# A change to a kernel

A Trainium2 kernel in Tile. Each change is traced through the code before it is run; then its result is given, and at the end why.

## The inputs

From the reference program:

~~~python
D_MODEL = 1024
BATCH = 1
SEQ = 512
DEPTH = 2
CHUNK = 64
PLE_DIM = 256
NORM_EPS = 1e-6
N_EVEN = (DEPTH + 1) // 2
N_ODD = DEPTH // 2
A_HEADS = 8
A_HEAD_DIM = 64
A_KV_DIM = 64
A_WIDTH = A_HEADS * A_HEAD_DIM
IDX_HEADS = 4
IDX_DIM = 64
TOPK_MAX = 256
B_HEADS = 8
B_HEAD_DIM = 64
B_WIDTH = B_HEADS * B_HEAD_DIM
DECAY_LORA = 64
AAA_LORA = 64
GATE_LORA = 128
RWKV_GN_EPS = 64e-5
A_COLS = (A_WIDTH, A_KV_DIM, A_KV_DIM, IDX_HEADS * IDX_DIM, IDX_DIM, IDX_HEADS)
B_COLS = (B_WIDTH, B_WIDTH, B_WIDTH, DECAY_LORA, AAA_LORA, GATE_LORA)
A_TOTAL = sum(A_COLS)
B_TOTAL = sum(B_COLS)
MIX_WIDTH = A_WIDTH + B_WIDTH
C_INNER = 2 * D_MODEL
C_HEADS = 4
C_HEAD_DIM = C_INNER // C_HEADS
C_CONV = 4
C_QKV_BLOCK = 4
C_GN_EPS = 1e-5
FFN_HIDDEN = -(-(8 * D_MODEL) // (3 * 256)) * 256
kernel_name = "hybrid_dsa_rwkv7_mlstm_trunk"
~~~

The reference program's inputs, by name, type and shape:

~~~text
x: float32 [1, 512, 1024]
p: float32 [2, 1, 512, 256]
mix_norm: float32 [2, 1024]
a_q_gain: float32 [1, 64]
a_k_gain: float32 [1, 64]
w_in_e: float32 [1, 1024, 2756]
b_mu: float32 [1, 1792]
b_w0: float32 [1, 512]
b_w2: float32 [1, 64, 512]
b_a0: float32 [1, 512]
b_a2: float32 [1, 64, 512]
b_g2: float32 [1, 128, 512]
b_k_k: float32 [1, 512]
b_k_a: float32 [1, 512]
b_r_k: float32 [1, 8, 64]
b_gn_g: float32 [1, 512]
b_gn_b: float32 [1, 512]
w_out_e: float32 [1, 1024, 1024]
c_w_up: float32 [1, 1024, 4096]
c_conv_w: float32 [1, 4, 1, 2048]
c_conv_b: float32 [1, 2048]
c_wq: float32 [1, 512, 4, 4]
c_wk: float32 [1, 512, 4, 4]
c_wv: float32 [1, 512, 4, 4]
c_w_if: float32 [1, 6144, 8]
c_b_i: float32 [1, 4]
c_b_f: float32 [1, 4]
c_mh_g: float32 [1, 2048]
c_skip: float32 [1, 2048]
c_w_down: float32 [1, 2048, 1024]
ffn_norm: float32 [2, 1024]
ffn_w_gate: float32 [2, 1024, 2816]
ffn_w_up: float32 [2, 1024, 2816]
ffn_w_down: float32 [2, 2816, 1024]
ple_w: float32 [2, 256, 1024]
ple_norm: float32 [2, 1024]
ple_w_gate: float32 [2, 1024, 1024]
~~~

## The kernel

This version passes the check below. Parts that the changes do not touch are left out, as marked.

~~~python
from collections import deque
from contextlib import ExitStack, contextmanager
import numpy as np
import concourse.bass as bass
import concourse.tile as tile
from concourse import mybir
F32 = mybir.dt.float32
F32R = mybir.dt.float32r
I32 = mybir.dt.int32
AF = mybir.ActivationFunctionType
OP = mybir.AluOpType
AX = mybir.AxisListType
PSUM = bass.MemoryType.PSUM
DRAM = bass.MemoryType.DRAM
P = 128
S = 512
# ... lines 17 to 22 left out
NT = S // P
# ... lines 24 to 28 left out
VECS = [("mix_norm0", 8), ("mix_norm1", 8), ("ffn_norm0", 8), ("ffn_norm1", 8),
        ("ple_norm0", 8), ("ple_norm1", 8), ("mu", 14), ("w0", 4), ("a0", 4), ("kk", 4), ("ka", 4),
        ("rk", 4), ("gng", 4), ("gnb", 4), ("qg", 1), ("kg", 1), ("cw", 64), ("cb", 16), ("mhg", 16), ("skip", 16)]
# ... lines 32 to 37 left out
def tl(c, n=P):
    return slice(c * n, (c + 1) * n)
class Trunk:
    def __init__(self, ctx, tc, a):
# ... lines 42 to 47 left out
        self.dram = pool("scratch", 1, space=DRAM)
        self.slots = deque()
        self.slot_of = {}
        self.kept = self.due = self.xhi = None
        self.xd = self.dram.tile([KD, P, S], F32, name="xd")
        self.ped = self.dram.tile([KD, P, S], F32, name="ped")
        self.more(pool("arena", 1), SLOTS)
        self.first_rows()
    def more(self, pool, n):
        self.slots.extend((pool, f"{pool.name}{i}") for i in range(n))
    def take(self, name="t", dt=F32):
        slot = self.slots.popleft()
        t = slot[0].tile([P, S], dt, name=name, tag=slot[1], bufs=1)
        self.slot_of[id(t)] = t, slot
        return t
    def takes(self, n, name="t", dt=F32):
        return [self.take(name, dt) for _ in range(n)]
    def pair(self, name):
        return self.takes(2, name, F32R)
    def give(self, *tiles):
        if self.kept is not None:
            self.kept.extend(tiles)
            return
        for t in tiles:
            self.slots.append(self.slot_of.pop(id(t))[1])
    def first_rows(self):
        self.vecs = self.cpool.tile([P, NV], F32, name="vecs")
        self.nc.sync.dma_start(self.vecs, self.a["vecs"])
    def constants(self):
        nc, cp = self.nc, self.cpool
        self.ones = cp.tile([P, P], F32, name="ones")
        nc.vector.memset(self.ones, 1.0)
        def tri(m, op):
            nc.gpsimd.affine_select(out=m, in_=self.ones, compare_op=op, fill=0.0, base=0,
# ... lines 82 to 100 stand in the diff
        self.heads = lambda j: hsel[:, j]
        nc.gpsimd.memset(hsel, 0.0)
        self.hblk = cp.tile([P, P], F32, name="hblk")
        nc.gpsimd.memset(self.hblk, 0.0)
        for b in range(2):
            for j in range(4):
                nc.gpsimd.memset(hsel[64 * b:64 * b + 64, j, 2 * j + b:2 * j + b + 1], 1.0)
            nc.gpsimd.memset(self.hblk[64 * b:64 * b + 64, 64 * b:64 * b + 64], 1.0)
        self.center = cp.tile([P, P], F32, name="center")
        nc.vector.scalar_tensor_tensor(self.center, self.hblk, -1.0 / 64, self.ident, op0=OP.mult, op1=OP.add)
        self.causal = cp.tile([P, 2 * P], F32, name="causal")
        nc.gpsimd.memset(self.causal[:, :P], 0.0)
        nc.gpsimd.affine_select(out=self.causal[:, P:], in_=self.ones, compare_op=OP.is_ge, fill=0.0, base=0,
                                pattern=[[1, P]], channel_multiplier=-1)
        own = cp.tile([P, 19], F32, name="own")
        self.ka1, self.mu1, self.qkg = own[:, 0:4], own[:, 4:18], own[:, 18:19]
        nc.vector.tensor_scalar(self.ka1, self.vec("ka", 0, 4), -1.0, 1.0, op0=OP.mult, op1=OP.add)
        nc.vector.tensor_scalar(self.mu1, self.vec("mu", 0, 14), -1.0, 1.0, op0=OP.mult, op1=OP.add)
        nc.vector.tensor_tensor(self.qkg, self.vec("qg"), self.vec("kg"), op=OP.mult)
    def vec(self, name, i=0, n=1):
        c = VCOL[name] + i
        return self.vecs[:, c:c + n]
    def aux(self, name="aux"):
        return self.paux.tile([P, S], F32, name=name, tag="aux", bufs=self.naux)
    def bank(self, name):
        return self.pmm.tile([P, S], F32, name=name, tag="mm", bufs=self.nmm)
    @contextmanager
    def later(self, by):
        p = self.tc.cur_priority
        self.tc.cur_priority = p + by
        yield
        self.tc.cur_priority = p
    def weights(self, src, n):
        nc = self.nc
        raw = self.wraw.tile([P, n], F32, name="wraw", tag="wraw")
        nc.sync.dma_start(raw, src)
        hi = self.wsp.tile([P, n], F32R, name="whi", tag="whi")
        lo = self.wsp.tile([P, n], F32R, name="wlo", tag="wlo")
        nc.scalar.copy(hi, raw)
        self.wlo_engine.tensor_tensor(lo, raw, hi.bitcast(F32), op=OP.subtract)
        return hi, lo
    def split(self, hi, lo, src):
        self.nc.scalar.copy(hi, src)
# ... lines 144 to 148 left out
    def stack(self, st, src, half):
        a, b = (slice(64 * i, 64 * i + 64) for i in (half, 1 - half))
        self.nc.scalar.copy(st[a], src[a])
# ... lines 152 to 155 left out
    def project(self, src, xhi, xlo, m=P, cols=None):
        nc = self.nc
        n = len(xhi)
        outs, runs = [], {}
        for run in cols or [slice(0, S)]:
# ... lines 161 to 173 left out
        if xhi is self.xhi and self.due:
# ... lines 175 to 177 left out
    def rsqrt(self, v, n, name):
# ... lines 179 to 186 left out
        for _ in range(3):
# ... lines 188 to 203 left out
    def sums(self, groups, sel, ps=None):
        nc = self.nc
        ps = self.aux("sums") if ps is None else ps
        for i in range(len(groups[0])):
            for g, tiles in enumerate(groups):
                self.quarter(ps, g, sel(i), tiles[i], i == 0, i == len(tiles) - 1)
        return self.turned(ps)
    def quarter(self, ps, g, left, right, start, stop):
        self.nc.tensor.matmul(ps[32 * g:32 * g + 32, :P], left, right, start=start, stop=stop,
                              tile_position=(0, 32 * g))
    def turned(self, ps):
        nc = self.nc
        rows = self.sm.tile([P, P], F32, name="rows", tag="rows")
        nc.scalar.copy(rows, ps[:, :P])
        nc.tensor.transpose(ps[:, P:2 * P], rows, self.ident)
        return ps[:, P:2 * P].rearrange("p (g n) -> p g n", n=32)
    def spread(self, v, copy=None):
# ... lines 221 to 223 left out
        (copy or nc.vector.tensor_copy)(e.rearrange("p (c n k) -> p c n k", c=NT, n=n),
                                        v.unsqueeze(3).to_broadcast([P, NT, n, P // n]))
        ps = self.aux("spread")
# ... lines 227 to 235 left out
    def norm_split(self, m, gain):
        nc = self.nc
        g = self.vec(gain, m)
        hi, lo = self.pair("x")
# ... lines 240 to 243 left out
    def norm_square(self, m):
        nc = self.nc
        if m == 0:
            nc.scalar.activation(self.acc, self.x[m], AF.Square)
        else:
            sq = self.take()
            nc.scalar.activation(sq, self.x[m], AF.Square)
            nc.gpsimd.tensor_tensor(self.acc, self.acc, sq, op=OP.add)
            self.give(sq)
# ... lines 253 to 256 left out
    def norm_rms(self, acc, ps=None):
        nc = self.nc
        ps = self.sums([[acc[:, tl(c)]] for c in range(NT)], lambda i: self.ones[:, :32], ps)
# ... lines 260 to 262 left out
        pb = self.spread(r.unsqueeze(2))
        self.rstd = self.take()
        nc.scalar.copy(self.rstd, pb)
# ... lines 266 to 268 left out
    def load_x(self, src=None):
        self.x = self.takes(KD)
        for m in range(KD):
            self.nc.sync.dma_start(self.x[m], (self.a["x"] if src is None else src)[m])
    def even(self):
        nc, a = self.nc, self.a
        with ExitStack() as ctx:
            self.rp = ctx.enter_context(self.tc.tile_pool(name="even", bufs=1))
            four = lambda name: self.rp.tile([P, 4, S], F32, name=name)
            self.Rt, self.bonus, self.gate = four("Rt"), four("bonus"), four("gate")
# ... lines 279 to 296 left out
    def first(self):
        nc, a = self.nc, self.a
        runs = [(a["w_ikw"], 68), (a["w_in"][14], P), (a["w_in"][15], P)]
        self.norm_begin()
        self.x = self.takes(KD)
        raws = {}
        def load_w(i, half):
            src, m = runs[i]
            raw = raws[i, half] = self.take()
            nc.sync.dma_start(raw[:, :4 * m], src[:, 4 * m * half:4 * m * half + 4 * m])
# ... lines 307 to 312 left out
        outs = [self.aux("mm") for _ in runs]
        for k in range(KD):
            self.norm_split(k, "mix_norm0")
            for i, (_, m) in enumerate(runs):
                half, c = divmod(k, 4)
                if c == 0:
                    raw = raws[i, half]
                    n = 4 * m
                    raws[i, half] = hi, lo = self.pair("w")
                    nc.scalar.copy(hi[:, :n], raw[:, :n])
                    nc.vector.tensor_tensor(lo[:, :n], raw[:, :n], hi[:, :n].bitcast(F32), op=OP.subtract)
                    self.give(raw)
                hi, lo = raws[i, half]
# ... lines 326 to 330 left out
        for hl in raws.values():
# ... lines 332 to 335 left out
        self.norm_rms(self.acc, self.ppo.tile([P, S], F32, name="ss", tag="po", bufs=1))
        self.give(*self.x)
        tiles = []
        for (_, m), ps in zip(runs, outs):
# ... lines 340 to 342 left out
    def taken(self, i, m=P, src=None):
        o = self.take()
        ps = self.project(self.a["w_in"][i] if src is None else src, self.xhi, self.xlo, m)
# ... lines 346 to 354 left out
    def in_proj(self, ikw, *iq):
        nc, a = self.nc, self.a
        lora = self.takes(2)
# ... lines 358 to 366 left out
        sg, av = self.takes(4), self.takes(4)
        sigmoids = []
        for j in range(4):
            ps = self.aux("decay")
            nc.tensor.matmul(ps, lora[0][:, tl(j)], wa, start=True, stop=True)
            sigmoids.append(nc.scalar.activation(sg[j], ps, AF.Sigmoid, bias=self.vec("w0", j)))
            ps = self.aux("a")
# ... lines 374 to 381 left out
        inv = self.takes(4)
# ... lines 383 to 385 left out
        with self.tc.issue_after(last.ins):
            for j in range(4):
                nc.scalar.activation(inv[j], sg[j], AF.Exp, scale=EXP_HALF)
                nc.scalar.activation(dec[j], sg[j], AF.Exp, scale=-EXP_HALF)
                nc.scalar.copy(self.PL[:, :, j], dec[j].rearrange("p (n t) -> p n t", t=64)[:, :, 63])
        self.give(self.reset)
        self.KK, self.Bt, self.Kt = [], [], []
        def key(j, ks):
            d3 = dec[j].rearrange("p (n t) -> p n t", t=64)
            sq = self.take()
            nc.scalar.activation(sq, ks, AF.Square, scale=self.vec("kk", j))
            ps = self.sums([[sq[:, tl(c)]] for c in range(NT)], self.heads)
            self.give(sq)
            v = self.sm.tile([P, 8], F32, name="kkv", tag="kkv")
            nc.vector.tensor_scalar(v.rearrange("p (c n) -> p c n", n=2), ps[:, :, :2], 1e-24, None, op0=OP.max)
            pb = self.spread(self.rsqrt_act(v, 8, "rk").rearrange("p (c n) -> p c n", c=NT), nc.scalar.copy)
            kk, bt, kt = self.takes(3)
            self.KK.append(kk)
            self.Bt.append(bt)
            self.Kt.append(kt)
            nc.gpsimd.tensor_tensor(bt, av[j], inv[j], op=OP.mult)
# ... lines 407 to 412 left out
            nc.gpsimd.tensor_tensor(kt, av[j], inv[j], op=OP.mult)
# ... lines 414 to 418 left out
        self.give(*inv)
# ... lines 420 to 433 left out
        for j in range(4):
            rs = self.shifted(j)
            nc.gpsimd.tensor_tensor(self.Rt[:, j], rs, dec[j], op=OP.mult)
            nc.vector.scalar_tensor_tensor(self.bonus[:, j], rs, self.vec("rk", j), av[j], op0=OP.mult, op1=OP.mult)
# ... lines 438 to 442 left out
        for j in range(4):
            gp = self.aux("gate")
            nc.tensor.matmul(gp, g2[:, tl(j)], xg, start=True, stop=True)
            bp = self.aux("bonus")
            bo, gate = self.bonus[:, j], self.gate[:, j]
            nc.tensor.matmul(bp, self.hblk, bo, start=True, stop=True)
            nc.vector.tensor_tensor(bo, bp, vs[j], op=OP.mult)
            nc.scalar.copy(gate, gp)
            nc.vector.scalar_tensor_tensor(bo, bo, self.vec("gnb", j), gate, op0=OP.add, op1=OP.mult)
            nc.scalar.mul(gate, gate, self.vec("gng", j))
        self.give(xg, g2)
        self.V = []
        for c in range(NT):
            ps = self.aux("vtok")
            for j in range(4):
                nc.tensor.matmul(ps[:, tl(j)], vs[j][:, tl(c)], self.center, start=True, stop=True)
            self.V.append(self.take())
            nc.scalar.copy(self.V[c], ps)
# ... lines 461 to 463 left out
    def scores(self):
        nc = self.nc
        iwt = self.rp.tile([P, NT, 4], F32, name="iwt")
        for c in range(1, NT):
            pt = self.aux("pt")
# ... lines 469 to 474 left out
        ik = self.pair("ik")
        for hp in (0, 64):
            nc.scalar.copy(ik[0][hp:hp + 64], self.ikw[0:64])
# ... lines 478 to 480 left out
        for c in range(1, NT):
# ... lines 482 to 484 left out
            for h in range(4):
                ps = self.aux("logit")
# ... lines 487 to 497 left out
    def choose(self, c, i):
# ... lines 499 to 504 left out
        else:
            nc.vector.tensor_scalar(acc, acc, -2.9e38, MASKED, op0=OP.is_gt, op1=OP.mult)
    def rms_heads(self, tiles, name):
        nc = self.nc
        n = 2 * len(tiles)
        sqs = self.takes(len(tiles))
        for sq, t in zip(sqs, tiles):
            nc.scalar.activation(sq, t, AF.Square)
        ps = self.sums([[sq[:, tl(c)] for sq in sqs] for c in range(NT)], self.heads)
# ... lines 514 to 518 left out
    def keys_in(self):
        nc = self.nc
        kv = self.taken(16)
        rk = self.rms_heads([kv], "rkk")
        yield
        k2, self.vt = self.takes(2)
        vt = self.vt
        nc.scalar.copy(k2[0:64], kv[0:64])
        nc.scalar.copy(k2[64:128], kv[0:64])
        pb = self.spread(rk[:, :, 0:1])
        nc.vector.scalar_tensor_tensor(k2, pb, self.qkg, k2, op0=OP.mult, op1=OP.mult)
        self.k2 = self.pair("k2")
        self.split(*self.k2, k2)
        self.give(k2)
        for c in range(NT):
            pt = self.aux("pt")
            nc.tensor.transpose(pt[:, :P], kv[:, tl(c)], self.ident)
            nc.scalar.copy(vt[:, 64 * c:64 * c + 64], pt[:, 64:128])
        self.give(kv)
    def attend(self):
# ... lines 539 to 542 left out
        yield
        self.ya = [self.pair("ya") for _ in range(4)]
        halves = [slice(0, 64), slice(64, 128)]
        po = {}
        def probs(n, c):
            return [self.big[n % 3][:, S * hp:S * hp + P * (c + 1)] for hp in range(2)]
        def score(n, c, j):
# ... lines 550 to 555 left out
            for hp, pr in enumerate(probs(n, c)):
                s = st[:, tl(hp)]
                self.stack(s, self.q[j][:, tl(c)], hp)
                if ps is None or c > 1:
# ... lines 560 to 567 left out
            for hp, pr in enumerate(probs(n, c)):
                nc.scalar.activation(pr, pr, AF.Exp, scale=rq[:, hp:hp + 1], bias=mx[:, hp:hp + 1],
                                     accum_out=rs[:, hp:hp + 1])
            nc.vector.reciprocal(rs, rs)
            for hp, pr in enumerate(probs(n, c)):
                nc.vector.tensor_scalar(pr, pr, rs[:, hp:hp + 1], None, op0=OP.mult)
        turned = {}
        def turn(n, c, j):
            w = P * (c + 1)
            turned[n] = []
            pt = None
            for hp, pr in enumerate(probs(n, c)):
                o = 256 * hp if c < 2 else 0
                if pt is None or c > 1:
                    pt, pT = self.bank("pt"), self.take()
                for s in range(c + 1):
                    nc.tensor.transpose(pt[:, o + P * s:o + P * s + P], pr[:, tl(s)], self.ident)
                nc.scalar.copy(pT[:, o:o + w], pt[:, o:o + w])
                turned[n].append((pT, o))
        def values(n, c, j):
            if j == 0:
                po[c] = self.ppo.tile([P, S], F32, name="po", tag="po", bufs=1)
            pts = turned.pop(n)
            for s in range(c + 1):
                for r, (pT, o) in zip(halves, pts):
                    nc.tensor.matmul(po[c][r, tl(j)], self.vt[:, 64 * s:64 * s + 64], pT[:, o + P * s:o + P * s + P],
                                     start=s == 0, stop=s == c)
            self.give(pts[0][0])
            if c > 1:
                self.give(pts[1][0])
            if j == 3:
                for i, (hi, lo) in enumerate(self.ya):
                    self.split(hi[:, tl(c)], lo[:, tl(c)], po[c][:, tl(i)])
        todo = [(n, *divmod(n, 4)) for n in range(16)]
        for n in range(16 + 3):
            for f, lag in ((score, 0), (turn, 2), (values, 3)):
                if 0 <= n - lag < 16:
# ... lines 605 to 619 stand in the diff
        nc = self.nc
# ... lines 621 to 628 stand in the diff
                nc.sync.dma_start(ab[p0:p0 + 8].rearrange("h (s t) -> s h t", t=32),
                                  r3[32 * b:32 * b + 32, :, 32 * (b % 2):32 * (b % 2) + 32])
        nc.sync.dma_start(self.big[1][:, :1024], ab)
    def solve(self):
        nc = self.nc
        two = lambda t: t[:, :1056].rearrange("p (e r) -> p e r", r=528)[:, :, :512].rearrange(
            "p e (s t) -> p e s t", t=32)[:, :, :, :16]
        x, u, w = two(self.big[0]), two(self.big[1]), self.big[2]
        nc.gpsimd.memset(self.big[0][:, :1056], 0.0)
        nc.gpsimd.memset(self.big[0][:, :1024:33], 1.0)
        for s in range(14, -1, -1):
            n = 15 - s
            w4 = w[:, :2 * n * n].rearrange("p (e c t) -> p e c t", e=2, t=n)
            nc.vector.tensor_tensor(w4, x[:, :, s + 1:, s + 1:],
                                    u[:, :, s, s + 1:].unsqueeze(2).to_broadcast([P, 2, n, n]), op=OP.mult)
            last = nc.vector.tensor_reduce(x[:, :, s + 1:, s], w4, axis=AX.X, op=OP.add, negate=True)
        tb = self.dram.tile([P, 32 * 32], F32, name="tb")
        nc.sync.dma_start(tb, self.big[0][:, :1024])
        self.invt = self.takes(2, "invt")
        for i, t in enumerate(self.invt):
            for b in range(4):
# ... lines 650 to 657 stand in the diff
        d, dt = self.take("d"), self.invt[two]
        raw = [self.raws[2 * two + i].rearrange("s (h t) -> s h t", t=64) for i in range(2)]
        nc.vector.transpose(d, dt)
        f = self.take()
        ps = self.aux("half")
        for n in range(16):
            for b in range(4):
                r, o = slice(32 * b, 32 * b + 16), 32 * (b % 2)
                nc.tensor.matmul(ps[32 * b:32 * b + 32, tl(n, 32)], raw[n // 8][r, n % 8, o:o + 32], dt[r, tl(n, 32)],
                                 start=True, stop=True, tile_position=(32 * b, 32 * b))
        nc.scalar.activation(f, ps, AF.Identity, scale=self.mlate)
        yield
        ps = self.aux("half")
        for n in range(16):
            for b in range(4):
                r = slice(32 * b, 32 * b + 32)
                nc.tensor.matmul(ps[r, tl(n, 32)], f[r, tl(n, 32)], d[r, tl(n, 32)], start=True, stop=True,
                                 tile_position=(32 * b, 32 * b))
# ... lines 676 to 681 stand in the diff
            for b in (0, 64):
                nc.tensor.matmul(ps[b + 32:b + 64, tl(n, 32)], raw[n // 8][b:b + 32, n % 8, 32:64],
                                 dt[b:b + 32, tl(n, 32)], start=True, stop=True, tile_position=(b, b + 32))
        nc.scalar.copy(f[32:64], ps[32:64])
        nc.vector.tensor_copy(f[96:128], ps[96:128])
        yield
        ps = self.aux("corner")
        for n in range(16):
# ... lines 690 to 713 stand in the diff
            self.nc.tensor.transpose(ps[:, tl(j)], src[j][:, tl(c)], self.ident)
        return ps
    def rwkv(self):
        self.r = [{} for _ in range(NT)]
        self.state = None
        def chain(*gens):
            for g in gens:
                yield from g
        def front(c):
            return chain(self.r_in(c), *([self.corner(c // 2)] if c % 2 == 0 else []), self.r_apply(c),
                         self.r_read(c))
        def back(c):
            return chain(self.r_step(c), self.r_out(c))
        at = chain(self.attend(), self.mixes())
        em = self.embed(0)
        done = object()
        def merge(main, *rest):
            due = [0.0] * len(rest)
            while next(main, done) is not done:
                for i, (g, n) in enumerate(rest):
                    due[i] += n
                    while due[i] >= 1:
                        due[i] -= 1
                        next(g, None)
        next(em)
        merge(front(0), (at, 1.2), (em, 0.6))
        for c in range(1, NT):
            b = back(c - 1)
            merge(front(c), (b, 1), (at, 0.7 if c < 3 else 0.8), (em, 0.05))
            merge(b, (at, 1))
        merge(back(NT - 1), (at, 0.5), (em, 0.3))
        for _ in chain(at, em):
            pass
    def r_in(self, c):
        nc, r = self.nc, self.r[c]
        r["B"], r["K"] = Bk, Kk = self.takes(2)
# ... lines 750 to 759 stand in the diff
        yield
        for g in range(2):
            ps = self.aux("akv")
            for h in range(4 * g, 4 * g + 4):
                for k in (slice(0, 64), slice(64, 128)):
                    nc.tensor.matmul(ps[k, tl(h % 4, 64)], ak[k, tl(h, 64)], self.V[c][k, tl(h, 64)],
                                     start=True, stop=True)
            nc.scalar.copy(z4[g][:, :, 64:128], ps[:, :256].rearrange("p (h k) -> p h k", k=64))
            yield
        self.give(ak)
        nc.scalar.copy(Bk, self.tokens(self.Bt, c))
        yield
        nc.scalar.copy(Kk, self.tokens(self.Kt, c))
# ... lines 773 to 854 stand in the diff
                lambda h: X[h // 4][:, P * (h % 4) + 64:P * (h % 4) + 128])
# ... lines 856 to 882 stand in the diff
        nc.vector.tensor_scalar(v.rearrange("p (j n) -> p j n", n=2), ps[:, :, :2], 1.0 / 64, 64e-5, op0=OP.mult, op1=OP.add)
        rv = self.rsqrt_act(v, 8, "rv").rearrange("p (j n) -> p j n", n=2)
        yield
        yield
        pb = self.spread(rv)
        nc.vector.tensor_tensor(y, y, pb, op=OP.mult)
        b3 = self.bonus[:, :, tl(c)]
        (nc.gpsimd if c < NT - 1 else nc.vector).tensor_tensor(b3, y3, b3, op=OP.add)
# ... lines 891 to 897 stand in the diff
        nc, a = self.nc, self.a
        self.give(*self.k2, self.vt, *self.bias)
        self.load_x()
        for m in range(KD):
            ps = self.project(a["w_out"][m][:, :S], *zip(*self.ya))
            nc.vector.tensor_tensor(self.x[m], self.x[m], ps, op=OP.add)
            yield
    def out_proj(self, after):
        nc, a = self.nc, self.a
        self.norm_begin()
        for m in range(KD):
            ps = self.project(a["w_out"][m][:, S:], *zip(*self.yb))
            nc.vector.tensor_tensor(self.x[m], self.x[m], ps, op=OP.add)
            self.norm_tile(m, after)
        self.norm_end()
        for hl in self.ya + self.yb:
            self.give(*hl)
    def odd(self, after):
        self.up_proj()
        self.mlstm_gates()
        self.H = [{} for _ in range(4)]
        self.wlo_engine = self.nc.gpsimd
        steps = {"k": self.m_scores, "z": self.m_gate, "n": self.m_num, "t": self.m_tail, "d": self.m_down}
        for s in "k0 z0 n0 k1 t0 z1 n1 d0 k2 t1 z2 n2 d1 k3 t2 z3 n3 t3 d2".split():
            if s == "d0":
                self.load_x(self.xd)
            if s == "t3":
                em = self.embed(1)
                for _ in range(4):
                    next(em)
            steps[s[0]](int(s[1]))
        for _ in em:
            pass
# ... lines 931 to 934 left out
    def fold_maps(self):
        nc, a = self.nc, self.a
        raw, rec, prod = self.takes(3)
        nc.sync.dma_start(raw[:, :192], a["c_qkv"])
        wif = self.take()
        nc.sync.dma_start(wif[:, :384], a["c_w_if"])
        w4 = [raw[:, tl(w, 64)].rearrange("p (q i j) -> p q i j", i=4, j=4) for w in range(3)]
        r4 = rec[:, :384].rearrange("p (q i n) -> p q i n", i=4, n=24)
        gates = self.take()
        def total(out, n):
            nc.vector.tensor_reduce(out, prod[:, :4 * n].rearrange("p (n j) -> p n j", j=4), axis=AX.X, op=OP.add)
        for w in range(3):
            for q in range(4):
                g = wif[:, 128 * w + 32 * q:128 * w + 32 * q + 32].rearrange("p (j g) -> p g j", g=8)
                nc.vector.tensor_tensor(prod[:, tl(q)].rearrange("p (i g j) -> p i g j", i=4, j=4),
                                        w4[w][:, q].unsqueeze(2).to_broadcast([P, 4, 8, 4]),
                                        g.unsqueeze(1).to_broadcast([P, 4, 8, 4]), op=OP.mult)
# ... lines 952 to 955 left out
        for q in range(4):
            nc.vector.tensor_tensor(prod[:, tl(q, 64)].rearrange("p (i l j) -> p i l j", i=4, j=4),
                                    w4[0][:, q].unsqueeze(2).to_broadcast([P, 4, 4, 4]),
                                    w4[1][:, q].unsqueeze(1).to_broadcast([P, 4, 4, 4]), op=OP.mult)
        total(gates[:, :64], 64)
        nc.vector.tensor_copy(r4[:, :, :, 16:20], gates[:, :64].rearrange("p (q i l) -> p q i l", i=4, l=4))
        nc.vector.tensor_copy(r4[:, :, :, 20:24], w4[2])
        rows = self.dram.tile([16 * P, 24], F32, name="maps")
        nc.sync.dma_start(rows.rearrange("(p r) n -> p (r n)", r=16), rec[:, :384])
        self.give(raw, wif, rec, prod, gates)
# ... lines 966 to 972 left out
        nc.gpsimd.affine_select(out=self.mblk, in_=self.ones[:, :32], compare_op=OP.is_ge, fill=0.0, base=0,
                                pattern=[[-4, 32]], channel_multiplier=1)
        nc.gpsimd.affine_select(out=self.mblk, in_=self.mblk, compare_op=OP.is_ge, fill=0.0, base=3,
                                pattern=[[4, 32]], channel_multiplier=-1)
    def block_diagonal(self, out, rows):
        self.nc.gpsimd.tensor_tensor(
            out.rearrange("p (t b l) -> p t b l", b=32, l=4), rows.unsqueeze(2).to_broadcast([P, 4, 32, 4]),
            self.mblk.unsqueeze(1).unsqueeze(3).to_broadcast([P, 4, 32, 4]), op=OP.mult)
    def up_proj(self):
        nc, a = self.nc, self.a
        self.xm, self.xc = self.takes(16), self.takes(16)
        self.gps = self.paux.tile([P, S], F32, name="gates", tag="gates", bufs=1)
        nc.tensor.matmul(self.gps[:, :P], self.ones, self.causal[:, :P], start=True, stop=False)
        def gates(i):
            for w, src in enumerate((self.xc[i], self.xm[i])):
                for c in range(NT):
                    nc.tensor.matmul(self.gps[32 * c:32 * c + 8, :P], self.maps[:, i, tl(w, 8)], src[:, tl(c)], start=False,
                                     stop=i == 15 and w == 1, tile_position=(0, 32 * c))
# ... lines 991 to 1003 left out
    def mlstm_gates(self):
# ... lines 1005 to 1010 left out
        nc.scalar.copy(rows[:, :P], self.gps[:, :P])
        pg = self.aux("gt")
        nc.tensor.transpose(pg[:, :P], rows[:, :P], self.ident)
        self.give(rows)
        nc.vector.tensor_tensor(g, pg[:, :P].rearrange("p (c n) -> p c n", n=32)[:, :, :8],
                                bif.unsqueeze(1).to_broadcast([P, NT, 8]), op=OP.add)
# ... lines 1017 to 1031 left out
        pi, pf = self.aux("gi"), self.aux("gf")
# ... lines 1033 to 1035 left out
        rows = self.takes(5)
        one, F, A, M, E = (r[:4] for r in rows)
        nc.vector.memset(one, 1.0)
        nc.scalar.copy(E, pf[:4])
# ... lines 1040 to 1045 left out
        self.mrow = self.dram.tile([4, S], F32, name="mrow")
        nc.sync.dma_start(self.mrow, M)
        pa = self.aux("ga")
# ... lines 1049 to 1052 left out
        nc.scalar.copy(self.ae, pa[:, :32])
        self.give(*rows)
    def m_gate(self, h):
        nc = self.nc
        self.H[h]["z"] = zs = self.takes(4)
# ... lines 1058 to 1063 left out
    def m_scores(self, h):
        nc, a, H = self.nc, self.a, self.H[h]
        xc = self.xc[4 * h:4 * h + 4]
        xhi, xlo = self.takes(4, "xchi", F32R), self.takes(4, "xclo", F32R)
        for i in range(4):
            self.split(xhi[i], xlo[i], xc[i])
        whi, wlo = self.pair("qk")
        self.block_diagonal(whi, self.qkhi[:, tl(h, 4)].bitcast(F32))
        self.block_diagonal(wlo, self.qklo[:, tl(h, 4)].bitcast(F32))
        qhi, qlo = self.takes(4, "qhi", F32R), self.takes(4, "qlo", F32R)
        for i in range(4):
            ps = self.aux("q")
# ... lines 1076 to 1082 left out
        nc.sync.dma_start(Mb, self.mrow[h:h + 1].to_broadcast([P, S]))
        H["p"], H["pt"], H["at"] = [], [], []
        pd = self.paux.tile([P, S], F32, name="den", tag="gates", bufs=1)
        for c in range(NT):
            o = min(P * c, 256)
            n = S - o
            H["at"].append(o)
            ps = self.aux("S")
# ... lines 1091 to 1103 left out
            if c < 3:
                both = self.pair("p")
# ... lines 1106 to 1115 left out
    def m_num(self, h):
# ... lines 1117 to 1120 left out
        vhi, vlo = self.takes(4, "vhi", F32R), self.takes(4, "vlo", F32R)
        for c in range(NT):
            ps = self.aux("v")
# ... lines 1124 to 1126 left out
            nc.vector.tensor_reduce(mean, ps, axis=AX.X, op=OP.add, negate=True)
# ... lines 1128 to 1132 left out
        for i in range(4):
            ps = self.aux("num")
# ... lines 1135 to 1141 left out
            nc.scalar.copy(num[i], ps)
            if i == 0:
                nc.gpsimd.tensor_tensor(acc, num[i], num[i], op=OP.mult)
            else:
                sq = self.take()
                nc.scalar.activation(sq, ps, AF.Square)
                nc.gpsimd.tensor_tensor(acc, acc, sq, op=OP.add)
                self.give(sq)
# ... lines 1150 to 1152 left out
    def m_tail(self, h):
# ... lines 1154 to 1163 left out
        pb = self.spread(self.rsqrt(d, NT, "hn").unsqueeze(2))
        H["y"] = []
        for i in range(4):
# ... lines 1167 to 1171 left out
            hi, lo = self.pair("y")
# ... lines 1173 to 1175 left out
    def m_down(self, h, after=None):
        nc, a, H = self.nc, self.a, self.H[h]
        for m in range(KD):
            ps = self.project(a["c_w_down"][h, m], *zip(*H["y"]))
# ... lines 1180 to 1184 left out
    def ffn(self, i, after):
        nc, a = self.nc, self.a
        h = []
        for j in range(NH):
# ... lines 1189 to 1192 left out
            gt, ut = self.takes(2)
# ... lines 1194 to 1197 left out
            hi, lo = self.pair("h")
# ... lines 1199 to 1203 left out
        for m in range(KD):
            ps = self.project(a["ffn_w_down"][i, m], *zip(*h))
# ... lines 1206 to 1210 left out
    def embed(self, i):
        nc, a = self.nc, self.a
        ph = []
        for k in range(2):
            raw = self.take()
            hi, lo = self.pair("p")
            nc.sync.dma_start(raw, a["p"][i, k])
            self.split(hi, lo, raw)
            self.give(raw)
            ph.append((hi, lo))
        self.pe = []
        for m in range(KD):
            ps = self.project(a["ple_w"][i, m], *zip(*ph))
            e = self.take("pe")
            nc.scalar.copy(e, ps)
# ... lines 1226 to 1230 left out
            yield
        for hl in ph:
            self.give(*hl)
    def ple(self, i, after):
# ... lines 1235 to 1246 left out
        whole, halves = slice(0, S), [slice(0, S // 2), slice(S // 2, S)]
        for m in range(KD):
# ... lines 1249 to 1252 left out
            if after:
                gated(m, self.project(w, xhi, xlo), whole, nc.gpsimd)
# ... lines 1255 to 1257 left out
            elif m < KD - 1:
                gated(m, self.project(w, xhi, xlo), whole, nc.gpsimd if m < KD - 2 else nc.vector)
                rstd = self.rstd
                nc.sync.dma_start(a["out"][m], self.x[m])
            else:
                for cols, pg in zip(halves, self.project(w, xhi, xlo, cols=halves)):
# ... lines 1264 to 1269 left out
def trunk(tc, a, stages=("even", "odd")):
    nc = tc.nc
    with ExitStack() as ctx:
        t = Trunk(ctx, tc, a)
        t.wlo_engine = nc.vector
        def banks(ctx, mm, aux):
            t.nmm, t.naux = mm, aux
# ... lines 1277 to 1283 left out
        t.more(ctx.enter_context(tc.tile_pool(name="more", bufs=1)), MORE)
# ... lines 1285 to 1310 left out
def pack(inp):
    a = {}
    a["x"] = inp["x"][0].T.reshape(KD, P, S)
    a["p"] = inp["p"][:, 0].transpose(0, 2, 1).reshape(2, 2, P, S)
# ... lines 1315 to 1348 left out
def kernel(**inputs):
# ... lines 1350 to 1354 left out
    a["out"] = nc.dram_tensor("out_0_dram", (KD, P, S), F32, kind="ExternalOutput").ap()
# ... lines 1356 to 1359 left out
    return np.ascontiguousarray(y.reshape(D, S).T).reshape(1, S, D)
~~~

## The check

Each version is built for the chip and then run in the instruction-level simulator with its race detector on. The run must end, and the outputs must be finite and agree with the reference within bounds. A version can fail by a data race, a semaphore race, a deadlock, NaN or inf, wrong values, a read of memory that it has not written, or a refusal by the build. The simulator fills memory that was never written with NaN and refuses most reads of bytes that still belong to an earlier tile. Tile gives a tile its slot at its first write; tiles of one tag take their slots in the order in which the code first writes them, while other ready work may be reordered; a deadlock over slots is found when the kernel is built.

## Change 1, to the kernel above

~~~diff
--- before.py
+++ after.py
@@ -82,19 +82,14 @@
                                     pattern=[[1, P]], channel_multiplier=-1)
             return m
         self.ident = tri(cp.tile([P, P], F32, name="ident"), OP.is_equal)
-        self.mincl = cp.tile([P, P], F32, name="mincl")
-        tri(self.mincl, OP.is_ge)
-        nc.gpsimd.memset(self.mincl[0:64, 64:128], 0.0)
+        self.mincl = cp.tile([P, 64], F32, name="mincl")
+        self.mstrict = cp.tile([P, 64], F32, name="mstrict")
         work = self.take()
-        tri(work[:, :P], OP.is_gt)
-        self.mstrict = cp.tile([P, 64], F32, name="mstrict")
-        for r in (slice(0, 64), slice(64, 128)):
-            nc.gpsimd.tensor_copy(self.mstrict[r], work[r, r])
+        for i, (m, op) in enumerate(((self.mincl, OP.is_ge), (self.mstrict, OP.is_gt))):
+            tri(work[:, tl(i)], op)
+            for r in (slice(0, 64), slice(64, 128)):
+                nc.gpsimd.tensor_copy(m[r], work[r, P * i + r.start:P * i + r.stop])
         self.give(work)
-        self.mdiag = cp.tile([P, 4], F32, name="mdiag")
-        nc.gpsimd.memset(self.mdiag, 0.0)
-        for b in range(4):
-            nc.gpsimd.memset(self.mdiag[32 * b:32 * b + 32, b:b + 1], 1.0)
         self.mlate = cp.tile([P, 1], F32, name="mlate")
         nc.vector.tensor_reduce(self.mlate, self.ident.rearrange("p (b t) -> p b t", t=32)[:, :, 16:], axis=AX.XY, op=OP.add)
         hsel = cp.tile([P, 4, 32], F32, name="hsel")
@@ -605,15 +600,19 @@
                     f(*todo[n - lag])
                     yield
         self.give(*self.q)
-    def pair_products(self, left, right, c, g):
-        ps = self.aux("pair")
-        r = slice(64 * g, 64 * g + 64)
-        for j in range(4):
-            for i in range(2):
-                t = slice(P * c + 64 * i, P * c + 64 * i + 64)
-                self.nc.tensor.matmul(ps[64 * i:64 * i + 64, tl(j, 64)], left[j][r, t], right[j][r, t],
-                                      start=True, stop=True)
-        return ps[:, :256].rearrange("p (j t) -> p j t", t=64)
+    def pair_products(self, lefts, right, c):
+        ps = [self.aux("pair") for _ in range(2)]
+        for l, left in enumerate(lefts):
+            for j in range(4):
+                o = slice(256 * l + 64 * j, 256 * l + 64 * j + 64)
+                for i in range(2):
+                    t = slice(P * c + 64 * i, P * c + 64 * i + 64)
+                    for g in range(2):
+                        r = slice(64 * g, 64 * g + 64)
+                        self.nc.tensor.matmul(ps[g][64 * i:64 * i + 64, o], left[j][r, t], right[j][r, t],
+                                              start=True, stop=True)
+        n = len(lefts)
+        return [p[:, :256 * n].rearrange("p (l j t) -> p l j t", j=4, t=64) for p in ps]
     def parity(self, t, g):
         return t.rearrange("p (j g t) -> p j g t", g=2, t=64)[:, :, g]
     def pairs_ab(self):
@@ -621,8 +620,8 @@
         self.raws = self.takes(NT, "raw")
         ab = self.dram.tile([P, 32 * 32], F32, name="ab")
         for c, raw in enumerate(self.raws):
-            for g in range(2):
-                nc.scalar.copy(self.parity(raw, g), self.pair_products(self.Bt, self.KK, c, g))
+            for g, ps in enumerate(self.pair_products([self.Bt], self.KK, c)):
+                nc.scalar.copy(self.parity(raw, g), ps[:, 0])
             r3 = raw.rearrange("s (h t) -> s h t", t=64)
             for b in range(4):
                 p0 = b * 32 + c * 8
@@ -650,8 +649,7 @@
                 p0 = 32 * b + 16 * i
                 nc.sync.dma_start(t[32 * b:32 * b + 32].rearrange("t (m s) -> t m s", s=32),
                                   tb[p0:p0 + 16].rearrange("m (t s) -> t m s", s=32))
-        self.invs, self.offs = [None, None], [None, None]
-        self.inv, self.off = [None] * NT, [None] * NT
+        self.inv = [None] * NT
         return last
     def corner(self, two):
         nc = self.nc
@@ -676,6 +674,15 @@
         inv = self.take("inv")
         nc.vector.tensor_tensor(inv, d, ps, op=OP.subtract)
         nc.vector.transpose(dt, inv)
+        for i in range(2):
+            self.inv[2 * two + i] = whole = self.take("inv")
+            w4 = whole.rearrange("p (h b t) -> p h b t", h=8, t=32)
+            i4 = inv[:, tl(i, 256)].rearrange("p (h t) -> p h t", t=32)
+            for b in range(4):
+                s = slice(32 * b, 32 * b + 32)
+                nc.gpsimd.tensor_copy(w4[s, :, b % 2], i4[s])
+                if b % 2:
+                    nc.gpsimd.memset(w4[s, :, 0], 0.0)
         yield
         ps = self.aux("corner")
         for n in range(16):
@@ -690,24 +697,13 @@
             for b in (0, 64):
                 nc.tensor.matmul(ps[b:b + 32, tl(n, 32)], f[b + 32:b + 64, tl(n, 32)], inv[b + 32:b + 64, tl(n, 32)],
                                  start=True, stop=True, tile_position=(b + 32, b))
-        off = d
-        nc.scalar.mul(off[0:32], ps[0:32], -1.0)
-        nc.vector.tensor_scalar(off[64:96], ps[64:96], -1.0, None, op0=OP.mult)
-        self.invs[two], self.offs[two] = inv, off
         for i in range(2):
-            c = 2 * two + i
-            self.inv[c], self.off[c] = (t[:, tl(i, 256)].rearrange("p (h t) -> p h t", t=32) for t in (inv, off))
-        self.give(dt, f, *self.raws[2 * two:2 * two + 2])
-        yield
-    def expand(self, out, c, g):
-        nc = self.nc
-        o4 = out.rearrange("s (h b t) -> s h b t", b=4, t=32)
-        h = slice(4 * g, 4 * g + 4)
-        nc.gpsimd.tensor_tensor(o4, self.inv[c][:, h].unsqueeze(2).to_broadcast([P, 4, 4, 32]),
-                                self.mdiag.unsqueeze(1).unsqueeze(3).to_broadcast([P, 4, 4, 32]), op=OP.mult)
-        for b in (0, 2):
-            r = slice(32 * b, 32 * b + 32)
-            nc.gpsimd.tensor_copy(o4[r, :, b + 1], self.off[c][r, h])
+            whole = self.inv[2 * two + i]
+            w4, p4 = (t.rearrange("p (h b t) -> p h b t", h=8, t=32) for t in (whole, ps[:, tl(i, 256)]))
+            nc.scalar.mul(w4[0:32, :, 1], p4[0:32, :, 0], -1.0)
+            nc.vector.tensor_scalar(w4[64:96, :, 1], p4[64:96, :, 0], -1.0, None, op0=OP.mult)
+        self.give(d, dt, f, inv, *self.raws[2 * two:2 * two + 2])
+        yield
     def tokens(self, src, c):
         ps = self.aux("tok")
         for j in range(4):
@@ -750,10 +746,11 @@
         ak = self.take()
         r["z"] = self.takes(2)
         z4 = [z.rearrange("p (h k) -> p h k", k=P) for z in r["z"]]
-        for g in range(2):
-            nc.vector.tensor_tensor(self.parity(ak, g), self.pair_products(self.Kt, self.KK, c, g),
-                                    self.mstrict.unsqueeze(1).to_broadcast([P, 4, 64]), op=OP.mult)
-            yield
+        for g, ps in enumerate(self.pair_products([self.Kt], self.KK, c)):
+            nc.vector.tensor_tensor(self.parity(ak, g), ps[:, 0], self.mstrict.unsqueeze(1).to_broadcast([P, 4, 64]),
+                                    op=OP.mult)
+        yield
+        yield
         psk = self.tokens(self.KK, c)
         for g in range(2):
             nc.scalar.copy(z4[g][:, :, 0:64], psk[:, tl(g, 256)].rearrange("p (h k) -> p h k", k=64))
@@ -773,82 +770,84 @@
         yield
     def r_apply(self, c):
         nc, r = self.nc, self.r[c]
-        z, tt = r["z"], self.takes(2, "tt")
+        z, inv = r["z"], self.inv[c]
         r["X"] = self.takes(2)
-        for g in range(2):
-            self.expand(tt[g], c, g)
         for g in range(2):
             ps = self.aux("apply")
             for i in range(4):
-                nc.tensor.matmul(ps[:, tl(i)], tt[g][:, tl(i)], z[g][:, tl(i)], start=True, stop=True)
+                for k in (slice(0, 64), slice(64, 128)):
+                    nc.tensor.matmul(ps[k, tl(i)], inv[k, tl(4 * g + i, 64)], z[g][k, tl(i)], start=True, stop=True)
             nc.scalar.mul(r["X"][g], ps, -1.0)
             yield
-        self.give(*z, *tt)
+        self.give(*z, inv)
     def r_read(self, c):
         r = self.r[c]
         Rt = [self.Rt[:, j] for j in range(4)]
-        mask = self.mincl.rearrange("p (b t) -> p b t", t=64).unsqueeze(1).to_broadcast([P, 4, 2, 64])
-        for name, left in (("rb", self.Bt), ("rk", self.Kt)):
-            r[name] = self.takes(2)
-            for g in range(2):
-                self.nc.vector.tensor_tensor(
-                    r[name][g].rearrange("p (j b t) -> p j b t", b=2, t=64),
-                    self.pair_products(left, Rt, c, g).unsqueeze(2).to_broadcast([P, 4, 2, 64]), mask, op=OP.mult)
-                yield
+        mask = self.mincl.unsqueeze(1).unsqueeze(1).to_broadcast([P, 2, 4, 64])
+        r["rbk"] = self.takes(2)
+        for t, ps in zip(r["rbk"], self.pair_products([self.Bt, self.Kt], Rt, c)):
+            self.nc.vector.tensor_tensor(t.rearrange("p (l j t) -> p l j t", j=4, t=64), ps, mask, op=OP.mult)
+            yield
+        yield
+        yield
         if c == NT - 1:
-            self.give(*self.KK, *self.Bt, *self.Kt, *self.invs, *self.offs)
+            self.give(*self.KK, *self.Bt, *self.Kt)
     def r_step(self, c):
         nc, r = self.nc, self.r[c]
-        Bk, Kk, V = r["B"], r["K"], self.V[c]
+        Bk, Kk, V, rbk = r["B"], r["K"], self.V[c], r["rbk"]
         head = lambda h: (h // 2, slice(64 * (h % 2), 64 * (h % 2) + 64))
+        chunks = [slice(0, 64), slice(64, 128)]
         W, U = self.WU(c)
-        ps = self.aux("q")
-        for h in range(8):
+        ps = [self.aux("gh") for _ in range(2)]
+        each = [(i, k, h) for j in range(4) for i, k in enumerate(chunks) for h in (2 * j, 2 * j + 1)]
+        for n in range(0, 16, 4):
+            for left, right in ((Bk, None), (Kk, V)):
+                for i, k, h in each[n:n + 4]:
+                    j, p = head(h)
+                    nc.tensor.matmul(ps[i][p, 256 + 64 * j:320 + 64 * j], left[k, tl(h, 64)],
+                                     U(h)[k] if right is None else right[k, tl(h, 64)],
+                                     start=n == 0 and right is None,
+                                     stop=n == 12 and right is not None and not (c or i))
+            for i, k, h in each[n:n + 4]:
+                j, p = head(h)
+                if c or i:
+                    nc.tensor.matmul(ps[i][p, tl(j, 64)], W(h)[k], Bk[k, tl(h, 64)], start=False, stop=n == 12)
+        gh = self.takes(2)
+        for i in range(2):
+            o = 0 if c or i else 256
+            nc.scalar.copy(gh[i][:, o:], ps[i][:, o:])
+        yield
+        r["q"] = q = self.take()
+        ps = [self.aux("q") for _ in range(2)]
+        for i, k, h in each:
             j, p = head(h)
-            nc.tensor.matmul(ps[p, tl(j)], W(h), r["rb"][h % 2][:, tl(h // 2)], start=True, stop=True)
-        r["q"] = q = self.take()
-        nc.vector.tensor_tensor(q.rearrange("p (j t) -> p j t", t=P), ps.rearrange("p (j t) -> p j t", t=P),
-                                self.Rt[:, :, tl(c)], op=OP.add)
+            nc.tensor.matmul(ps[i][p, tl(j, 64)], W(h)[k], rbk[h % 2][k, tl(j, 64)], start=True, stop=True)
+        q4 = q.rearrange("p (j i t) -> p j i t", i=2, t=64)
+        for i in range(2):
+            nc.vector.tensor_tensor(q4[:, :, i], ps[i][:, :256].rearrange("p (j t) -> p j t", t=64),
+                                    self.Rt[:, :, P * c + 64 * i:P * c + 64 * i + 64], op=OP.add)
         yield
         r["S"] = [self.state]
         for i in range(2):
             n = 2 * c + i
-            k = slice(64 * i, 64 * i + 64)
-            ps = self.aux("gh")
-            for j in range(4):
-                two = [(h, head(h)[1]) for h in (2 * j, 2 * j + 1)]
-                o = slice(256 + 64 * j, 256 + 64 * j + 64)
-                for h, p in two:
-                    nc.tensor.matmul(ps[p, o], Bk[k, tl(h, 64)], U(h)[k], start=True, stop=False)
-                for h, p in two:
-                    nc.tensor.matmul(ps[p, o], Kk[k, tl(h, 64)], V[k, tl(h, 64)], start=False, stop=True)
-                if n:
-                    for h, p in two:
-                        nc.tensor.matmul(ps[p, tl(j, 64)], W(h)[k], Bk[k, tl(h, 64)], start=True, stop=True)
             new = self.take()
             pl = self.PL[:, n].unsqueeze(2).to_broadcast([P, 4, 64])
             s3 = new[:, :256].rearrange("p (j v) -> p j v", v=64)
+            sh = gh[i][:, 256:]
             if n:
-                gh = self.take()
-                nc.scalar.copy(gh, ps)
-                yield
                 ps = self.aux("step")
                 state = self.state
                 for h in range(8):
                     j, p = head(h)
-                    nc.tensor.matmul(ps[p, tl(j, 64)], gh[p, tl(j, 64)], state[p, tl(j, 64)],
+                    nc.tensor.matmul(ps[p, tl(j, 64)], gh[i][p, tl(j, 64)], state[p, tl(j, 64)],
                                      start=True, stop=True)
-                sh = gh[:, 256:]
                 nc.vector.tensor_tensor(sh, sh, state[:, :256], op=OP.add)
                 nc.vector.tensor_tensor(sh, sh, ps[:, :256], op=OP.add)
-                nc.vector.tensor_tensor(s3, sh.rearrange("p (j v) -> p j v", v=64), pl, op=OP.mult)
-                self.give(gh)
-            else:
-                nc.vector.tensor_tensor(s3, ps[:, 256:].rearrange("p (j v) -> p j v", v=64), pl, op=OP.mult)
+            nc.vector.tensor_tensor(s3, sh.rearrange("p (j v) -> p j v", v=64), pl, op=OP.mult)
             self.state = new
             r["S"].append(new)
             yield
-        self.give(Bk, Kk)
+        self.give(Bk, Kk, *gh)
     def WU(self, c):
         X = self.r[c]["X"]
         return (lambda h: X[h // 4][:, P * (h % 4):P * (h % 4) + 64],
@@ -856,27 +855,38 @@
     def r_out(self, c):
         nc, r = self.nc, self.r[c]
         W, U = self.WU(c)
-        rb, rk, q, states = r["rb"], r["rk"], r["q"], r["S"]
+        rbk, q, states = r["rbk"], r["q"], r["S"]
         if c == NT - 1:
             self.yb = [self.pair("yb") for _ in range(4)]
             for j in range(4):
                 self.split(*(t[:, :P * c] for t in self.yb[j]), self.bonus[:, j, :P * c])
-        ps = self.aux("y")
-        for j in range(4):
-            two = [(h, slice(64 * (h % 2), 64 * (h % 2) + 64)) for h in (2 * j, 2 * j + 1)]
-            for h, p in two:
-                nc.tensor.matmul(ps[p, tl(j)], U(h), rb[h % 2][:, tl(j)], start=True, stop=False)
-            for h, p in two:
-                nc.tensor.matmul(ps[p, tl(j)], self.V[c][:, tl(h, 64)], rk[h % 2][:, tl(j)], start=False, stop=False)
-            for i in range(2):
-                k = slice(P * j + 64 * i, P * j + 64 * i + 64)
-                for h, p in two:
-                    if states[i] is not None:
-                        nc.tensor.matmul(ps[p, k], states[i][p, tl(j, 64)], q[p, k], start=False, stop=i == 1)
+        ps = [self.aux("y") for _ in range(2)]
+        chunks = [slice(0, 64), slice(64, 128)]
+        state = [x is not None for x in states]
+        for l in range(2):
+            for j in range(4):
+                for i, k in enumerate(chunks):
+                    for h in (2 * j, 2 * j + 1):
+                        left = U(h)[k] if l == 0 else self.V[c][k, tl(h, 64)]
+                        nc.tensor.matmul(ps[i][chunks[h % 2], tl(j, 64)], left,
+                                         rbk[h % 2][k, 256 * l + 64 * j:256 * l + 64 * j + 64],
+                                         start=l == j == 0, stop=l == 1 and j == 3 and not state[i])
+        for i in range(2):
+            for j in range(4):
+                for e in range(2):
+                    for p in chunks:
+                        if state[i]:
+                            v = slice(p.start + 32 * e, p.start + 32 * e + 32)
+                            nc.tensor.matmul(ps[i][v, tl(j, 64)], states[i][p, 64 * j + 32 * e:64 * j + 32 * e + 32],
+                                             q[p, P * j + 64 * i:P * j + 64 * i + 64], start=False, stop=j == 3,
+                                             tile_position=(p.start, v.start))
         y, sq = self.takes(2)
         y3 = y.rearrange("p (j t) -> p j t", t=P)
-        nc.scalar.activation(sq, ps, AF.Square)
-        nc.vector.tensor_tensor(y3, ps.rearrange("p (j t) -> p j t", t=P), self.gate[:, :, tl(c)], op=OP.mult)
+        y4, sq4 = (t.rearrange("p (j i t) -> p j i t", i=2, t=64) for t in (y, sq))
+        for i in range(2):
+            yi = ps[i][:, :256].rearrange("p (j t) -> p j t", t=64)
+            nc.scalar.activation(sq4[:, :, i], yi, AF.Square)
+            nc.vector.tensor_tensor(y4[:, :, i], yi, self.gate[:, :, P * c + 64 * i:P * c + 64 * i + 64], op=OP.mult)
         yield
         ps = self.sums([[sq[:, tl(j)]] for j in range(4)], self.heads)
         v = self.sm.tile([P, 8], F32, name="var", tag="var")
@@ -891,7 +901,7 @@
         if c == NT - 1:
             for j in range(4):
                 self.split(*(t[:, tl(c)] for t in self.yb[j]), b3[:, j])
-        self.give(y, sq, *rb, *rk, q, *r["X"], self.V[c], *(s for s in states[:2] if s is not None))
+        self.give(y, sq, *rbk, q, *r["X"], self.V[c], *(s for s in states[:2] if s is not None))
         if c == NT - 1:
             self.give(self.state)
     def mixes(self):
~~~

### Trace

1. Hunks in order.
- `constants`: `mincl` becomes [P, 64], both masks are cut from `work`, `mdiag` is removed.
- `pair_products`: two "aux" tiles, one per `g`, and a list of left operands; the `pairs_ab` and `r_in` callers are adapted.
- `solve`, `corner`: `invs`, `offs`, `off` and `expand` go; two `whole` slots hold the inverse.
- `r_apply`: 64-row matmuls into one "apply" tile.
- `r_read`: `rbk`, two slots instead of four.
- `r_step`: two "gh" banks and two "q" banks, new start and stop flags.
- `r_out`: two "y" banks, state matmuls with 32-partition outputs and `tile_position`.

2. Masks. For i=0, `tri(work[:, tl(0)], is_ge)` is copied as `work[0:64, 0:64]` and `work[64:128, 64:128]`. For i=1 the columns are 128:192 and 192:256, the diagonal blocks of the `is_gt` triangle. Every partition of both masks is written, and partition 64+s holds row s of the triangle, which is the diagonal block of the old `mincl`. The copies read partitions that the preceding GpSimd instruction wrote; that dependency goes through the tile `work`, which Tile tracks.

3. `pair_products`. Do two row tiles share a bank? Rows `r` follow `g`, and the output is `ps[g]`, so each bank sees a single row tile. With l=1, j=3, `o` is 448:512, the end of the bank. Every matmul has `start=True, stop=True` on its own columns; the Trainium skill, PSUM — Partial Sum Buffer, says the first-matmul flag clears bits and leaves data, so earlier results survive. `ps[:, 0]` is [P, 4, 64], the shape of `parity`. With one left operand only columns 0:256 are written and viewed.

4. Two live "aux" tiles. `naux` is set in lines left out. `first` holds three "aux" tiles in one interleaved loop, so a pair fits if the count is the same for this stage. In `r_read`, `ps[1]` is read after a `yield`, while other generators ask for "aux". That read needs only the finished matmuls, `mincl` and a slot already given back, so it can be scheduled and release its bank; no cycle forms.

5. `whole`. `w4` is [P, 8, 2, 32]. Partitions 0:32 get the inverse in block 0, and block 1 from `nc.scalar.mul(w4[0:32, :, 1], p4[0:32, :, 0], -1.0)`. Partitions 32:64 get the inverse in block 1 and zero in block 0. Partitions 64:96 and 96:128 repeat this, with the vector `tensor_scalar` for 64:96. All 512 columns are written before `r_apply`. `p4` has 256 columns with h=8, t=32, so b=1 and index 0 is valid; matmul n=8i+h wrote those columns on partitions 0:32 and 64:96 only, the ones read. Old `expand` put the inverse at block s//32 and `off` at b+1; modulo 2 this is the same matrix. GpSimd touches SBUF only.

6. Slots. `give(d, dt, f, inv, ...)` follows the last reads, and `whole` is given once, as `inv` in `r_apply(c)`. At `corner(0)` two more slots are held than before. At `corner(1)` the first two `whole` tiles are already back, where the old code still held `invs[0]` and `offs[0]`. `rbk` saves two, `gh` costs one, `tt` is gone. `SLOTS` is left out, so the total cannot be formed; the only rise is at c=0, where no `back` is running.

7. `r_apply`. `ps[k, tl(i)]` takes rows k and writes partitions k: row tile 0 writes quadrants 0 and 1, row tile 64 writes quadrants 2 and 3 of one bank. The same PSUM page quotes the vendor against different row tiles in one bank, but gives the measured collision for one bank and quadrant; these quadrants are disjoint. The operands are [64, 64] and [64, 128], head 4g+i. The dropped terms were the zero off-chunk blocks of `tt`.

8. "gh" flags. `each[n:n+4]` is one j, with (i,h) = (0,2j), (0,2j+1), (1,2j), (1,2j+1). At n=0 the four `Bk·U` matmuls start: one per bank and partition half, so each quadrant is cleared once, before anything accumulates there. `Kk·V` then adds on 256:320. The `W·Bk` matmul finds clear bits on 0:64 and overwrites. At n=4 columns 320:384 are clear, get overwritten, then added to. At n=12 the stop falls on `W·Bk`, or on `Kk·V` for c=0, i=0, the last write either way. Bank i sees only rows `chunks[i]`. For c=0, i=0 the copy starts at `o = 256`, and only `gh[0][:, 256:]` is read since `n` is 0; `c or i` equals the old `if n`.

9. `q`. `rbk[g]` is (l, j, t) with l=0 from `Bt`, so `rbk[h % 2][k, tl(j, 64)]` is the old `rb` block of chunk i. `q4[:, :, i]` puts it at column 128j+64i, which is where `r_out` reads `q[p, P * j + 64 * i:...]`. The `Rt` slice is the same tokens.

10. `r_out` values. `start=l == j == 0` holds for the four first matmuls, one per bank and half. Later j at l=0 overwrite cleared columns, and l=1 adds `V·rk` from columns 256+64j. The state matmul for p=64:128, e=1 has a [64, 32] left operand, output partitions 96:128 and position (64, 96), matching the start partitions; it adds onto set bits. `stop=j == 3` closes each quadrant. For c=0, `states[0]` is None and bank 0 stops at l=1, j=3. Only columns 0:256 are read. The ScalarE and VectorE reads of one bank are serialized by Tile.

11. `r_out` row tiles. Bank `ps[0]`, quadrant 2, is written by row tile 0 at l=1, j=3, h=7; two matmuls into `ps[1]` and one state matmul later, row tile 64 writes the same quadrant. Is that a collision? The PSUM page limits the measured case to different row tiles of one tiling mode. The first group has 64 rows by 64 columns, the second, through the `e` split, 64 by 32. Inside the second group row tile 0 keeps to quadrants 0 and 1 and row tile 64 to 2 and 3. In `ps[1]` the last 64×64 write lies eighteen matmuls behind the first write from the other row tile, again across the shape change. Whether 64×32 counts as a separate mode for the detector, the Trainium skill does not say.

12. Weighing. No fault certain on every schedule was found: the values, flags and first writes all close. The possible ones rank as the row-tile change of step 11 (a bank conflict), then the slot and bank counts of steps 4 and 6. The riskiest new access is the state matmul into `ps[0]` from row tile 64, closed by `v = slice(p.start + 32 * e, ...)` with `tile_position=(p.start, v.start)`, which changes the tile shape. The version should pass.

Verdict before the run: it passes the check (chance of passing: 72 in 100).

### Result

The version passed the check. It also gave the right result on a Trainium2 chip.

## Why change 1 passed

A near version failed with a data race:

~~~text
PsumBankConflict: PSUM bank conflict (core 0): PE WRITE(apply_2468) and the earlier PE WRITE(apply_2468) both use PSUM bank 6, partitions 32-63, and nothing orders them: the earlier instruction is PE instruction #1054 and engine PE is only synchronized with PE instructions through #1039. PSUM collision: two Tensor Engine matmuls from different row tiles (stationary operands at SBUF partitions 32 and 0, tiling mode 32x32) write the same PSUM bank quadrant (partitions 32-63 and 32-63) without ordering. The PE array runs different row tiles of one tiling mode concurrently; on trn2 this is NRT error 1004 (PSUM_COLLISION) at 4 or more fp32 columns per matmul and silently wrong sums at 1-2 columns [cut]
~~~

From that version to this one (the hunks that bear on the fault; 3 others are left out):

~~~diff
--- before.py
+++ after.py
@@ -676,4 +675,13 @@
         nc.vector.tensor_tensor(inv, d, ps, op=OP.subtract)
         nc.vector.transpose(dt, inv)
+        for i in range(2):
+            self.inv[2 * two + i] = whole = self.take("inv")
+            w4 = whole.rearrange("p (h b t) -> p h b t", h=8, t=32)
+            i4 = inv[:, tl(i, 256)].rearrange("p (h t) -> p h t", t=32)
+            for b in range(4):
+                s = slice(32 * b, 32 * b + 32)
+                nc.gpsimd.tensor_copy(w4[s, :, b % 2], i4[s])
+                if b % 2:
+                    nc.gpsimd.memset(w4[s, :, 0], 0.0)
         yield
         ps = self.aux("corner")
@@ -690,12 +698,10 @@
                 nc.tensor.matmul(ps[b:b + 32, tl(n, 32)], f[b + 32:b + 64, tl(n, 32)], inv[b + 32:b + 64, tl(n, 32)],
                                  start=True, stop=True, tile_position=(b + 32, b))
-        off = d
-        nc.scalar.mul(off[0:32], ps[0:32], -1.0)
-        nc.vector.tensor_scalar(off[64:96], ps[64:96], -1.0, None, op0=OP.mult)
-        self.invs[two], self.offs[two] = inv, off
         for i in range(2):
-            c = 2 * two + i
-            self.inv[c], self.off[c] = (t[:, tl(i, 256)].rearrange("p (h t) -> p h t", t=32) for t in (inv, off))
-        self.give(dt, f, *self.raws[2 * two:2 * two + 2])
+            whole = self.inv[2 * two + i]
+            w4, p4 = (t.rearrange("p (h b t) -> p h b t", h=8, t=32) for t in (whole, ps[:, tl(i, 256)]))
+            nc.scalar.mul(w4[0:32, :, 1], p4[0:32, :, 0], -1.0)
+            nc.vector.tensor_scalar(w4[64:96, :, 1], p4[64:96, :, 0], -1.0, None, op0=OP.mult)
+        self.give(d, dt, f, inv, *self.raws[2 * two:2 * two + 2])
         yield
     def tokens(self, src, c):
@@ -765,24 +771,14 @@
     def r_apply(self, c):
         nc, r = self.nc, self.r[c]
-        z, inv, off = r["z"], self.inv[c], self.off[c]
+        z, inv = r["z"], self.inv[c]
         r["X"] = self.takes(2)
-        ps = [self.aux("apply") for _ in range(2)]
         for g in range(2):
+            ps = self.aux("apply")
             for i in range(4):
-                for b in range(4):
-                    s = slice(32 * b, 32 * b + 32)
-                    nc.tensor.matmul(ps[g][s, tl(i)], inv[s, 4 * g + i], z[g][s, tl(i)], start=i == 0,
-                                     stop=i == 3 and b % 2 == 0,
-                                     tile_position=(32 * b, 32 * b))
-        for g in range(2):
-            for i in range(4):
-                for b in (0, 2):
-                    s, o = slice(32 * b, 32 * b + 32), slice(32 * b + 32, 32 * b + 64)
-                    nc.tensor.matmul(ps[g][o, tl(i)], off[s, 4 * g + i], z[g][s, tl(i)], start=False, stop=i == 3,
-                                     tile_position=(32 * b, 32 * b + 32))
-            nc.scalar.mul(r["X"][g], ps[g], -1.0)
-        yield
-        yield
-        self.give(*z)
+                for k in (slice(0, 64), slice(64, 128)):
+                    nc.tensor.matmul(ps[k, tl(i)], inv[k, tl(4 * g + i, 64)], z[g][k, tl(i)], start=True, stop=True)
+            nc.scalar.mul(r["X"][g], ps, -1.0)
+            yield
+        self.give(*z, inv)
     def r_read(self, c):
         r = self.r[c]
~~~

The weak place is TensorE writes from two row tiles into one PSUM bank and quadrant. The Trainium skill, PSUM — Partial Sum Buffer, gives the rule: row tiles of one tiling mode collide there. The message adds that such row tiles run concurrently.

The message names the tile "apply", partitions 32-63, stationary operands at partitions 32 and 0, mode 32x32. That fits the near version's `r_apply`. The diagonal matmul at `tile_position=(32 * b, 32 * b)` with b=1 writes partitions 32:64 from row tile 32. The `off` matmul at `tile_position=(32 * b, 32 * b + 32)` with b=0 writes the same partitions of `ps[g]` from row tile 0, and nothing stands between them but queue order.

This version folds the off block into `whole` inside `corner`, with `nc.scalar.mul(w4[0:32, :, 1], p4[0:32, :, 0], -1.0)` and its vector twin. One matmul, `nc.tensor.matmul(ps[k, tl(i)], inv[k, tl(4 * g + i, 64)], z[g][k, tl(i)], start=True, stop=True)`, then takes rows and output partitions from the same `k`. Row tile 0 writes partitions 0:64 and row tile 64 writes 64:128, so each quadrant has one row tile. The kernel before the change used all 128 rows of `tt[g]` per matmul, a single row tile.

The trace in hindsight. Step 7 decided it: in `r_apply` the two row tiles write disjoint quadrants. Step 11's count for `ps[1]` is false. For c above 0, sixteen state matmuls into `ps[0]` come between, so the last 64×64 write (h=7) lies seventeen matmuls behind the first write from row tile 0; eighteen fits only the h=6 write, the last into that quadrant. For c=0, `states[0]` is None and those sixteen are not issued, so the distances are one and two. Step 12 ranked the state matmuls of `r_out` as the riskiest access, while the near run shows the conflict in "apply". The pass settles step 11's doubt for the detector: the 64×32 writes after the 64×64 writes into `ps[0]` and `ps[1]` were not flagged, and the chip result was right. Whether the `e` split is what clears them is not run. Steps 4 and 6 rested on `naux` and `SLOTS`, both left out, and step 4 guessed the count from `first`; the build shows that banks and slots sufficed.

To carry over. When a full-height matmul is cut into row tiles, list for each PSUM bank and 32-partition quadrant which row tiles write it, and check that no two row tiles of one tiling mode share a quadrant without an ordering.
